# A change to a kernel

A Trainium2 kernel in raw Bass. Each change is traced through the code before it is run; then its result is given, and at the end why.

## The inputs

From the reference program:

~~~python
D_MODEL = 2048
BATCH = 1
SEQ = 256
DEPTH = 2
N_EVEN = (DEPTH + 1) // 2
N_ODD = DEPTH // 2
N_MEM = 256
ROPE_THETA = 500000.0
ROT_FRAC = 4
EPS = 1e-6
Q_BLOCK = 128
MLA_HEADS = 8
MLA_Q_RANK = 512
MLA_KV_RANK = 256
MLA_NOPE = 128
MLA_ROPE = 64
MLA_V = 128
MOBA_HEADS = 8
MOBA_DH = 128
MOBA_BLOCK = 256
MOBA_TOPK = 3
MOBA_QCHUNK = 32
SWA_HEADS = 16
SWA_KV_HEADS = 2
SWA_DH = 64
SWA_WINDOW = 128
DIL_HEADS = 6
DIL_DH = 128
DIL_PATTERNS = ((128, 1), (512, 4), (2048, 16))
MEM_HEADS = 4
MEM_DH = 128
MEMQ_W = MEM_HEADS * MEM_DH
EVEN_VW = MLA_HEADS * MLA_V + MOBA_HEADS * MOBA_DH + MEMQ_W
EVEN_SPLITS = (MLA_Q_RANK, MLA_KV_RANK, MLA_ROPE, 3 * MOBA_HEADS * MOBA_DH, MEMQ_W, EVEN_VW)
EVEN_IN = sum(EVEN_SPLITS)
ODD_VW = SWA_HEADS * SWA_DH + DIL_HEADS * DIL_DH + MEMQ_W
ODD_SPLITS = ((SWA_HEADS + 2 * SWA_KV_HEADS) * SWA_DH, 3 * DIL_HEADS * DIL_DH, MEMQ_W, ODD_VW)
ODD_IN = sum(ODD_SPLITS)
GRID_W = 64
CTX_LEN = 256
N_MIXERS = 2
N_LRU = (DEPTH + 1) // 2
def setup_inputs(seed=0):
    out = dict(first_inputs(seed))
    for name, value in second_inputs(seed + 1).items():
        if name != "x":
            out[name + "_2"] = value
    return out
def setup_inputs(seed=0):
    import zlib
    import numpy as np
    out = dict(_drawn_inputs(seed))
    spreads = {}
    factors = {'ev_norm_g': 8.0,
     'ev_q_norm_g': 8.0,
     'ev_kv_norm_g': 8.0,
     'ev_mem_norm_g': 8.0,
     'od_norm_g': 8.0,
     'od_sinks': 33.362,
     'od_mem_norm_g': 8.0,
     'final_norm_g': 2.807,
     'lru_conv_b_2': 3.117,
     'lru_gate_b_2': 25.695,
     'att_q_norm_2': 8.0,
     'att_k_norm_2': 8.0,
     'att_lambda_2': 6.981,
     'att_subln_2': 4.822}
    for name, (base, spread) in spreads.items():
        noise = np.random.default_rng([zlib.crc32(name.encode()), seed]).standard_normal(out[name].shape)
        drawn = base * np.exp(spread * noise) if base else spread * noise
        out[name] = __import__('jax').numpy.asarray(drawn.astype(out[name].dtype))
    for name, factor in factors.items():
        out[name] = (out[name] * factor).astype(out[name].dtype)
    return out
~~~

## The kernel

This version passes the check below. Parts that the changes do not touch are left out, as marked.

~~~python
import math
from contextlib import ExitStack
import numpy as np
import concourse.bass as bass
from concourse import mybir
F32 = mybir.dt.float32
F32R = mybir.dt.float32r
ACT = mybir.ActivationFunctionType
ALU = mybir.AluOpType
AX = mybir.AxisListType.X
P = 128
SEQ = 256
D = 2048
KT = D // P
TT = SEQ // P
EPS = 1e-6
NEG = -1e30
MLA_HEADS, MLA_QR, MLA_KVR, NOPE, ROPE, MLA_DV = 8, 512, 256, 128, 64, 128
# ... lines 19 to 22 left out
EV_CKV = MLA_QR
EV_KPE = EV_CKV + MLA_KVR
EV_LAT = EV_KPE + ROPE
EV_QKV = 0
EV_QM = EV_QKV + 3 * MOBA_HEADS * DH
EV_GATE = EV_QM + MEMW
# ... lines 29 to 38 left out
OD_GATE = OD_QM + MEMW
OD_VW = SWA_HEADS * SWA_DH + DIL_HEADS * DH + MEMW
OD_IN = OD_GATE + OD_VW
EV_QA = EV_QKV
EV_KVA = EV_QA + MLA_HEADS * (NOPE + ROPE)
ATT_HEADS, ATT_DH = 16, 64
GROUPS = 4
LRU_C = 8.0
LAM_INIT = 0.8 - 0.6 * math.exp(-0.3 * 1)
CHUNK = 512
SLOTS = 8
HIS = 4
UNIT = 2 * CHUNK
CONSTS = {}
MASKW = P + SEQ
def _lay_consts():
    at = 0
# ... lines 56 to 62 left out
def shape_constants():
    out = np.zeros((P, NCONST), np.float32)
    def put(name, a):
        at, width = CONSTS[name]
# ... lines 67 to 84 left out
    def mask(times):
        bias = np.where(times > 0, np.log(np.maximum(times, 1).astype(np.float64)), NEG).astype(np.float32)
# ... lines 87 to 101 left out
VEC_AT = {}
for _t, _tile in enumerate(VECTORS):
    _row = 0
    for _name, _, _n in _tile:
        VEC_AT[_name] = VEC_COL[_t] + _row
# ... lines 107 to 126 left out
MOBA = Heads("moba", "plain", EV_QKV, EV_QKV + 1024, EV_QKV + 2048, EV_GATE + EV_Y_B * P, EV_Y_B, "causal", SC128)
MLA = Heads("mla", "mla", EV_QA, EV_KVA, EV_KVA + NOPE, EV_GATE, 0, "causal", (NOPE + ROPE) ** -0.5)
# ... lines 129 to 137 stand in the diff
        self.even = heads in (MEM_EV, MOBA, MLA)
MOD_UNITS = iter(range(8 * N_MOD))
# ... lines 140 to 149 left out
def lay_turns(first, plan, units):
    turns, at = [], 0
    for j, (heads, i, counts, pairs) in enumerate(plan):
        gaps = []
        for count, p in zip(counts, pairs):
            gaps.append(with_mod(units[at:at + count], p))
            at += count
        turns.append(Turn(first + j, heads, i, gaps))
    assert at == len(units)
    return turns
def chunk_units(stage, chunks, per=8):
# ... lines 161 to 168 left out
MLA_TURNS = lay_turns(6, [(MLA, 0, (1, 2, 1, 0), (0, 0, 0, 0)), (MLA, 1, (1, 2, 1, 0), (0, 0, 0, 0)), (MLA, 2, (1, 1, 1, 0), (0, 0, 0, 0)),
# ... lines 170 to 172 left out
OUT_MID = with_mod(OUT_C1[4:] + [("ev_out", 10 * c + u) for c in range(2) for u in range(4)] + [("ev_out", u) for u in range(20, 32)], 8)
OUT_LAST = with_mod([("ev_out", 38), ("ev_out", 39)], 1)
# ... lines 175 to 183 stand in the diff
def _queue(units):
    RING.extend(units)
for _stage in ("mkv0", "mkv1", "ev_a"):
    _queue(chunk_units(_stage, range(2)))
_queue(EV_FIRST)
# ... lines 189 to 201 left out
_queue(OD_FIRST)
_queue(OD_SECOND)
_queue(OD_THIRD)
for _turn in OD_TURNS:
    for _gap in _turn.gaps:
# ... lines 207 to 213 stand in the diff
LO_BY = []
def shared_lo(name, u):
    return u % 2 == 1 and (name == "lru_out" and u >= 32 or name == "att_in" and u < 16)
SPLIT_BEFORE = []
# ... lines 218 to 224 stand in the diff
    LO_BY.append((_pool, _made[_pool]))
# ... lines 226 to 231 stand in the diff
def units_of(stage):
    return CHUNK_UNITS.get(stage, 8)
def multiplied(stage, c):
    return max(POS[stage, u] for u in range(c * units_of(stage), (c + 1) * units_of(stage))) + 1
# ... lines 236 to 241 left out
BANKS = {}
# ... lines 243 to 284 left out
YT = [("ev", p, 4 + j % 4) for j, p in enumerate((8, 9))] + [("ev", p, 2 + p % 2) for p in (4, 5, 6, 7)] + [("ev", p, 6 + p % 2) for p in range(4)] \
# ... lines 286 to 292 left out
def build(nc, t, consts, out):
    ctx = ExitStack()
    with ctx:
        def sb(name, shape, dtype=F32, owner=ctx):
            return owner.enter_context(nc.sbuf_tensor(name, shape, dtype))
        def sem(name):
            return ctx.enter_context(nc.semaphore(name))
        PS = ctx.enter_context(nc.psum_tensor("ps", [P, 8, CHUNK], F32))
        X = sb("x_res", [P, TT, D])
# ... lines 302 to 308 stand in the diff
        HS = sb("head_stats", [P, 2, 16])
        SC = sb("scalars", [P, 512])
        with ExitStack() as as_landed:
            RA = sb("ring", [P, SLOTS, UNIT], owner=as_landed)
        WL = sb("ring_lo", [P, SLOTS, UNIT], F32R)
        WH = sb("ring_hi", [P, HIS, UNIT], F32R)
# ... lines 315 to 326 left out
        BUF = sb("second_block", [P, 17536])
        FTH = sb("features_hi", [P, KT, 2 * SEQ], F32R)
        FTL = sb("features_lo", [P, KT, 2 * SEQ], F32R)
        def raw(U, n=UNIT):
            return RA[:, U % SLOTS, 0:n]
        def high(U, n=UNIT):
            return WH[:, SPLIT_BEFORE[U] % HIS, 0:n]
        def low(U, n=UNIT):
            return WL[:, U % SLOTS, 0:n]
        def const(name):
            at, width = CONSTS[name]
# ... lines 338 to 342 left out
        def at(v, i=None, per=0):
            return v if i is None else i * per + v
# ... lines 345 to 350 left out
        ident = const("ident")
        SUBG, QG, KG, SINK = BC[:, 0:128], BC[:, 128:192], BC[:, 192:256], BC[:, 256:272]
        MKV = MKVB[:].rearrange("p (l t c) -> p l t c", l=2, t=TT)
        HE = HB[:, 0:TT * EV_W].rearrange("p (t c) -> p t c", c=EV_W)
        HO = HB[:, 0:TT * OD_IN].rearrange("p (t c) -> p t c", c=OD_IN)
        MEMX = MEMB[:].rearrange("p (t d) -> p t d", t=TT)
        GR = GRB[:].rearrange("p (v c) -> p v c", c=P)
        HQ = AR[:, 0:TT * EV_LAT].rearrange("p (t c) -> p t c", c=EV_LAT)
# ... lines 359 to 367 left out
        S = a_s.rearrange("p (a c) -> p a c", a=2)
# ... lines 369 to 372 left out
        XN, CN, CX = (BUF[:, j * TT * D:(j + 1) * TT * D].rearrange("p (t d) -> p t d", t=TT) for j in range(3))
# ... lines 374 to 397 left out
        d_qk, d_v, d_g, d_y, d_qkt, d_e, d_pt, d_os = carve(BUF, 0, (3072, 2048, 1024, 4096, 3072, 2048, 1024, 1024))
# ... lines 399 to 401 left out
        DYT = d_y.rearrange("p (k s) -> p k s", s=SEQ)
        DQK = d_qkt.rearrange("p (h c) -> p h c", h=4)
# ... lines 404 to 409 stand in the diff
        DYH, DYL = FTH[:, :, 0:SEQ], FTL[:, :, 0:SEQ]
        s_const, s_consta, s_rows, s_mem, s_x, s_bc, s_ctx, s_fg, s_cx2, s_out = map(sem, (
            "const_loaded", "first_const_loaded", "vector_rows_loaded", "mem_loaded", "x_loaded", "bcast_loaded",
            "ctx_loaded", "final_g_loaded", "ctx_loaded_again", "out_stored"))
        s_w = [sem(f"weights_landed{j}") for j in range(SLOTS)]
        s_hi, s_lo, s_lop, s_wused = map(sem, ("weights_hi", "weights_lo_by_vector", "weights_lo_by_gpsimd", "weight_units_used"))
        s_vt, s_vec, s_cond, s_cs = map(sem, ("vectors_transposed", "vectors_ready", "cond_hi", "cond_ready"))
        s_sq, s_sqc, s_ms, s_rt, s_rs = map(sem, ("squares_summed", "chunk_squares_summed", "mean_square", "root_taken", "rstd_ready"))
        s_xn, s_xt, s_tmp, s_xh, s_xl = map(sem, ("rows_normalized", "rows_transposed", "features_scaled", "features_hi", "features_lo"))
        s_gd, s_ge, s_rh, s_re = map(sem, ("chunk_first_tile_done", "chunk_evicted", "residual_gated", "residual_added"))
        s_rope, s_kpe, s_kpt = map(sem, ("rope_done", "kpe_transposed", "kpe_ready"))
        s_kd, s_kdt, s_kts, s_t1, s_qk, s_sc, s_sm, s_mx, s_ex, s_pt, s_pe, s_o, s_rl, s_ys, s_yt, s_yh, s_ye = map(sem, (
            "swa_keys_doubled", "swa_keys_transposed", "swa_keys_ready", "head_qk_transposed", "head_qk_ready", "head_scores",
            "head_masked", "head_max", "head_exp", "head_p_transposed", "head_p_ready", "head_out", "head_recip", "head_y",
# ... lines 424 to 429 stand in the diff
        SQUARED = np.cumsum([2, 2, 4, 2, 2]).tolist()
        s_gw = [sem(f"gate_weights_landed{b}") for b in range(2)]
        s_cv, s_xc, s_gt, s_sg, s_gs, s_ab, s_w2a, s_w2, s_sqr, s_ix, s_b, s_sn, s_hsum, s_y, s_bv = map(sem, (
            "lru_conv_tap", "lru_conv", "lru_gates", "lru_sigmoids", "lru_silu", "lru_a", "lru_a2", "lru_1ma2", "lru_sqrt",
            "lru_ix", "lru_b", "lru_scan", "lru_sum", "lru_y", "lru_block_vectors"))
        s_yhi, s_ylo = map(sem, ("y_hi", "y_lo"))
        s_dg, s_gb, s_gbe = map(sem, ("gate_diag", "gate_bcast", "gate_bcast_ready"))
        s_dqe, s_dstep, s_tstep, s_pstep, s_dm, s_dp0, s_qn = map(sem, (
            "diff_chunk_evicted", "diff_head_step", "diff_tail_step", "diff_prep_step", "diff_qk_ms", "diff_qk_root", "diff_qk_normal"))
        s_e1, s_e2, s_e3, s_e4, s_e5, s_e8, s_e9, s_e10, s_e11, s_oe = map(sem, (
            "diff_qk_transposed", "diff_qk_ready", "diff_scores", "diff_max", "diff_exp", "diff_weights",
            "diff_w_transposed", "diff_w_ready", "diff_o", "diff_o_ready"))
        s_om, s_or, s_oy, s_dyt, s_dye = map(sem, ("diff_o_ms", "diff_o_root", "diff_y", "diff_y_transposed", "diff_y_ready"))
# ... lines 443 to 447 left out
        OUT_DONE = [max(j for j, unit in enumerate(OUT_UNITS) if unit[0] == c) + 1 for c in range(4)]
        OUT_FILL = ((0, 1), (2,), (3, 4), (5,), (6, 7), (8,), (9, 10), (11,))
        block = ctx.enter_context(nc.Block())
        def landed(U, i=None, per=0):
# ... lines 452 to 457 stand in the diff
        @block.sync
        def _(sp):
            sp.dma_start(CST[:], consts[:, 0:NCONST_ALL]).then_inc(s_const, 16)
            sp.dma_start(MEMX, t["mem"].rearrange("b (t p) d -> p (b t) d", p=P)).then_inc(s_mem, 16)
            for v, tile in enumerate(VECTORS):
                row = 0
                for name, layer, n in tile:
# ... lines 465 to 468 left out
                    sp.dma_start(GR[row:row + n, v, :], src.rearrange("(r c) -> r c", c=P)).then_inc(s_rows, 16)
                    row += n
            def unit(U, w, k0, nk, col, n, i=None, per=0):
# ... lines 472 to 478 stand in the diff
                for u in range(KT // 2):
                    unit(UNIT0[stage] + u, w, u * 2, 2, col0, CHUNK)
                with sp.Fori(1, count) as i:
                    for u in range(KT // 2):
                        unit(UNIT0[stage] + u, w, u * 2, 2, i * CHUNK + col0, CHUNK, i, KT // 2)
# ... lines 484 to 496 left out
            for U, (stage, u) in enumerate(RING[:FIRST_LOOPED]):
                weights(U, stage, u)
                if U == 3:
                    sp.dma_start(X[:], t["x"].rearrange("b (t p) d -> p (b t) d", p=P)).then_inc(s_x, 16)
                    sp.dma_start(CSTA[:], consts[:, NCONST_ALL:NCONST]).then_inc(s_consta, 16)
            gwv = t["lru_gate_w_2"][0].rearrange("d g n c e -> c d g n e")
            lw = t["lru_w_in_2"][0]
            def lru_units(i):
                loop = i is not None
                for b in range(2):
# ... lines 507 to 511 left out
                    if loop:
                        sp.wait_ge(s_gt, i * 2 + b - 1)
                    else:
                        sp.wait_ge(s_xn, 1)
                    for d in range(2):
                        for g in range(2):
                            sp.dma_start(GW[:, b, d * 2 + g, :], gwv[:, d, g, bass.ds(n, 1), :]).then_inc(s_gw[b], 16)
            lru_units(None)
            with sp.Fori(1, KT // 2) as i:
                lru_units(i)
            chunk_loop("lru_out", t["lru_w_out_2"][0], 0, 4)
            for u in range(KT // 2):
                unit(UNIT0["lru_out"] + 32 + u, t["lru_w_out_2"][0], u * 2, 2, 3 * CHUNK, CHUNK)
# ... lines 525 to 532 stand in the diff
            for j, (c, u) in enumerate(OUT_UNITS[:16]):
                unit(UNIT0["att_out"] + j, t["att_w_out_2"][0], u * 2, 2, c * CHUNK, CHUNK)
            with sp.Fori(2, 4) as i:
                for u in range(8):
                    unit(UNIT0["att_out"] + u, t["att_w_out_2"][0], u * 2, 2, i * CHUNK, CHUNK, i, 8)
            ov = out.rearrange("b (t p) d -> p (b t) d", p=P)
            for c in range(4):
                sp.wait_ge(s_re, RES0["att_out"] + c + 1)
                sp.dma_start(ov[:, :, c * CHUNK:(c + 1) * CHUNK], X[:, :, c * CHUNK:(c + 1) * CHUNK]).then_inc(s_out, 16)
            sp.wait_ge(s_out, 64)
        @block.tensor
        def _(pe):
            def split_ready(U, i=None, per=0):
# ... lines 546 to 551 stand in the diff
                    if hold is not None and m in hold:
                        pe.wait_ge(*hold[m])
                    for k in range(k0, k0 + nk):
                        xh, xl = x(k, m)
                        for j, (a, w) in enumerate(((xh, wh), (xh, wl), (xl, wh))):
# ... lines 557 to 563 stand in the diff
                    multiply(UNIT0[stage] + c * units + u, 2 * u, min(2, kt - 2 * u), kt, n, tiles, x, i, per)
            def xt(k, m):
                cols = slice(k * SEQ + m * P, k * SEQ + (m + 1) * P)
                return ATH[:, cols], ATL[:, cols]
            def project(stage, u, x=xt):
                c, j = divmod(u, units_of(stage))
                hold = {m: (s_ge, bank_free(stage, c, m)) for m in range(TT) if bank_free(stage, c, m)} if j == 0 else None
                k0, kt = {"uq": (KT, 4), "ukv": (KT + 4, 2)}.get(stage, (0, KT))
                tiles = [(m, BANKS[stage, c][m]) for m in range(TT)]
# ... lines 573 to 577 left out
            def out_of_even(u):
                c, j = divmod(u, 10)
                banks = ((0, 1), (4, 5), (2, 6), (0, 1))[c]
                hold = {8: {m: (s_ge, evicted("ev_b", 8)) for m in range(TT)}, 20: {m: (s_ye, 10) for m in range(TT)},
# ... lines 582 to 604 left out
            def fill_mod(u):
# ... lines 606 to 609 left out
                pe.wait_ge(s_w[U % SLOTS], landed(U))
# ... lines 611 to 614 left out
                mm.then_inc(s_wused, 1)
            def sum_mod(m, bank=MB):
                pe.wait_ge(s_mods, m + 1)
                if m:
# ... lines 619 to 625 stand in the diff
                bank = YT[j][2]
                H, gate = (HE, EV_GATE) if layer == "ev" else (HO, OD_GATE)
                before = [e for e in range(j) if YT[e][2] == bank]
                if before:
                    pe.wait_ge(s_ye, before[-1] + 1)
# ... lines 631 to 645 left out
            def head_turn(turn):
                h, i, n0 = turn.heads, turn.i, 2 * turn.number
                H = HE if turn.even else HO
# ... lines 649 to 658 left out
                for a in range(1 if h.pair else 2):
# ... lines 660 to 662 left out
                    if not h.pair:
                        for tt in range(TT):
                            k = h.k + (2 * i + a) * kv_width
                            rows = H[:, tt, k:k + P] if h.mem is None else MKV[:, h.mem, tt, k:k + P]
# ... lines 667 to 704 left out
                for a in range(2):
                    pe.wait_ge(s_pe, n0 + a + 1)
                    v = h.v if h.pair else h.v + (2 * i + a) * kv_width
                    for tt in range(TT):
                        kts = [kt for kt, t_ in h.blocks if t_ == tt]
                        for kt in kts:
                            rows = H[:, kt, v:v + w] if h.mem is None else MKV[:, h.mem, kt, v:v + w]
# ... lines 712 to 814 left out
            def od_out(u):
                c, j = divmod(u, 9)
                hold = None
                if u == 0:
                    hold = {1: (s_ge, evicted("od_c", 0))}
                elif j == 0:
                    hold = {m: (s_re, RES0["od_out"] + c - 1) for m in range(TT)} if c >= 2 else {0: (s_ye, len(YT)), 1: (s_modd, N_MOD)}
# ... lines 822 to 914 left out
            def ft(k, m):
# ... lines 916 to 933 left out
            def lat_normal(j):
                pe.wait_ge(s_re, RES0["lru_out"] + 3)
                pe.wait_ge(s_xn, 3 + j // 4)
# ... lines 937 to 943 left out
            def att_unit(i, u):
                part, v = divmod(u, 8)
                hold = None
                first = isinstance(i, int) and i < 0
                if part == 0:
                    tiles = [(2, 2), (3, 3)]
                    if v == 0:
                        wait(s_e2, i * 4 + 4)
                elif part == 1:
                    tiles = [(m, m) for m in range(4)]
                    if v == 0:
                        hold = {0: (s_re, RES0["att_out"]) if first else (s_dqe, i * 4 + 4), 2: (s_dqe, i * 4 + 5)}
                elif part == 2:
                    tiles = [(m, 4 + m) for m in range(4)]
                    if v == 0 and not first:
                        hold = {0: (s_e5, i * 8 + 8), 2: (s_e10, i * 8 + 8), 3: (s_oe, i * 8 + 8)}
                else:
                    tiles = [(2, 0), (3, 1)]
# ... lines 962 to 970 stand in the diff
                    wait(s_dye, i + 1)
                else:
                    pe.wait_ge(s_e2, i * 4 + (4 + j))
                for kt in range(4):
                    pe.transpose(PS[:, 2, kt * P:(kt + 1) * P], RQK[:, kt, j * P:(j + 1) * P], ident)
# ... lines 976 to 997 left out
            def weights_values(i, s):
# ... lines 999 to 1001 left out
                j = s // 2
# ... lines 1003 to 1008 stand in the diff
                for j in range(4):
                    for tt in range(TT):
                        col = (j % 2 * TT + tt) * P
                        mm = pe.transpose(PS[:, bank + j // 2, col:col + P], OS[:, tt, j * P:(j + 1) * P], ident)
# ... lines 1013 to 1026 left out
            for u in range(8):
                if u == 0:
                    pe.wait_ge(s_re, RES0["att_out"] - 1)
                pe.wait_ge(s_xl, lat + u + 1)
                att_unit(-1, u)
                if u == 4:
                    pe.wait_ge(s_xn, 5)
# ... lines 1034 to 1060 left out
            for s in range(8):
                if s < 7:
                    scores(last, s + 1)
                for j in OUT_FILL[s]:
                    if j == OUT_AHEAD:
                        pe.wait_ge(s_dqe, 4 * GROUPS)
# ... lines 1067 to 1074 left out
            pe.wait_ge(s_oe, 8 * GROUPS)
            y_transposes(last, 6)
            for j in range(2 * OUT_AHEAD, len(OUT_UNITS)):
                c, u = OUT_UNITS[j]
                if c >= 2 and u == 0:
                    pe.wait_ge(s_re, RES0["att_out"] + c - 1)
                out_unit(j)
        @block.scalar
        def _(act):
# ... lines 1084 to 1088 left out
            def hi(U, n=UNIT, i=None, per=0):
                act.wait_ge(s_w[U % SLOTS], landed(U, i, per))
                if SPLIT_BEFORE[U] >= HIS:
                    act.wait_ge(s_wused, at(SPLIT_UNITS[SPLIT_BEFORE[U] - HIS] + 1, i, per))
# ... lines 1093 to 1099 stand in the diff
                    U = SPLIT_UNITS[s]
                    hi(U, unit_width(*RING[U]))
                made[0] = max(made[0], end)
            def squares(r, rows, junk):
                for j, row in enumerate(rows):
                    if SQUARED[r] - len(rows) + j:
                        act.wait_ge(s_sq, SQUARED[r] - len(rows) + j)
                    act.activation(junk[:, 0:row.shape[-1]], row, ACT.Square, accum_out=ST[:, r, j:j + 1]).then_inc(s_sq, 1)
            sums = [0]
            def chunk_squares(tiles, sums_of, c, junk):
                for tt in range(TT):
                    if sums[0]:
                        act.wait_ge(s_sqc, sums[0])
                    act.activation(junk, tiles[:, tt, c * CHUNK:(c + 1) * CHUNK], ACT.Square, accum_out=sums_of[:, tt, c:c + 1]).then_inc(s_sqc, 1)
# ... lines 1114 to 1129 left out
            def evict(stage, c):
# ... lines 1131 to 1133 left out
                if stage in ("mkv0", "mkv1"):
                    rows = MKV[:, 0 if stage == "mkv0" else 1]
                elif stage == "ev_a":
                    rows, cols, n = HQ, slice(EV_CKV, EV_LAT) if c else slice(0, MLA_QR), EV_LAT - EV_CKV if c else MLA_QR
                elif stage == "ev_b":
                    rows, silu = HE, c >= EV_GATE // CHUNK
                elif stage == "uq":
                    rows, cols = HE, slice(EV_QA + c * CHUNK, EV_QA + (c + 1) * CHUNK)
                elif stage == "ukv":
                    rows, j0, cols = HE, 2, slice(EV_KVA + c * CHUNK, EV_KVA + (c + 1) * CHUNK)
                elif stage == "od_b":
                    rows, silu = HO, c >= OD_GATE // CHUNK
                else:
                    rows, silu, n, cols = HO, True, OD_IN % CHUNK, slice(OD_IN // CHUNK * CHUNK, OD_IN)
# ... lines 1148 to 1383 left out
            for u, behind in LAT_BEHIND.items():
# ... lines 1385 to 1388 left out
                else:
                    his("att_in", [u - 4])
            act.wait_ge(s_re, RES0["lru_out"] + 5)
            chunk_squares(CX, SQC, 3, BUF[:, 7680:8192])
            his("att_in", [4])
# ... lines 1394 to 1403 stand in the diff
            def exponentials(i, s, ahead=0):
                act.wait_ge(s_e4, i * 8 + (8 * ahead + s + 1))
                for c in range(2):
                    ins = act.activation(DE[:, s % 2, c, :], PS[:, 4 + c, :], ACT.Exp, bias=NM[:, s % 2, c:c + 1],
# ... lines 1408 to 1483 left out
                gate_rows_out(G_ATT, j, 4 + j % 2)
# ... lines 1485 to 1492 stand in the diff
            def link(ins):
                steps[0] += 1
# ... lines 1495 to 1507 stand in the diff
                    U = SPLIT_UNITS[s]
                    lo(U, unit_width(*RING[U]))
# ... lines 1510 to 1517 left out
            def mean_square_of_chunks(r, sums_of, summed):
                dve.wait_ge(s_sqc, summed)
                link(dve.tensor_reduce(ST[:, r, 0:TT], sums_of, AX, ALU.add))
                dve.tensor_scalar(ST[:, r, 0:TT], ST[:, r, 0:TT], 1.0 / D, EPS, ALU.mult, ALU.add).then_inc(s_ms, 1)
# ... lines 1522 to 1536 left out
            def rope(name, x, table, rot, lead):
                tab = const(table).rearrange("p (t z c) -> p t z c", t=TT, z=2)
                half = rot // 2
# ... lines 1540 to 1542 left out
                def part(v, first, end):
# ... lines 1544 to 1557 left out
            def residual_add(stage, c):
                dve.wait_ge(s_wused, multiplied(stage, c))
                for m in range(TT):
                    x = X[:, m, c * CHUNK:(c + 1) * CHUNK]
                    bank = 4 + m if (stage, c) == ("ev_out", 1) else 2 * (c % 2) + m if stage == "od_out" else ((0, 1), None, (2, 6), (0, 1))[c][m]
# ... lines 1563 to 1574 left out
            def ropes_behind(stage, u):
                heads = lambda H, first, end, c: (lambda tt: H[:, tt, first:end].rearrange("p (h c) -> p h c", c=c))
                if (stage, u) in (("ev_b", 8 * 4 + 1), ("ev_b", 8 * 5 + 1)):
                    half = u // 8 - 4
# ... lines 1579 to 1612 left out
            def head_turn(turn):
                h, i, n0 = turn.heads, turn.i, 2 * turn.number
                H = HE if turn.even else HO
# ... lines 1616 to 1652 left out
                for a in range(2):
                    dve.wait_ge(s_o, n0 + a + 1)
                    if h.pair:
                        dve.tensor_tensor(out=LS[:, a, :], in0=LS[:, a, :], in1=ES[:, a, :], op=ALU.add).then_inc(s_l2, 1)
# ... lines 1657 to 1673 left out
            dve.wait_ge(s_vt, 1)
            for v, rows in enumerate(VEC_ROWS):
# ... lines 1676 to 1682 stand in the diff
            x_lo = lambda j: ATL[:, j * 2 * SEQ:(j + 1) * 2 * SEQ]
            mem_hi = lambda j: M1H[:, j * 2 * SEQ:(j + 1) * 2 * SEQ]
# ... lines 1685 to 1698 left out
            dve.tensor_reduce(SC[:, 64:66], LVP.rearrange("p (z c) -> p z c", z=2), AX, ALU.add).then_inc(s_lam, 1)
# ... lines 1700 to 1710 left out
            y, z, z2, acc = SC[:, 0:32], SC[:, 68:100], SC[:, 100:132], SC[:, 132:164]
# ... lines 1712 to 1805 left out
            part = lambda T, c: (lambda j: T[:, 2 * j:2 * j + 2, c * SEQ:(c + 1) * SEQ])
# ... lines 1807 to 1926 left out
            def lru_residual(c, first=0, count=4, again=0):
                tiles = [CX[:, 0, :], CX[:, 1, :], X[:, 0, :], X[:, 1, :]][first:first + count]
# ... lines 1929 to 1963 left out
            def linker(s, i, per):
                done = [0]
                def link(ins):
                    done[0] += 1
                    ins.then_inc(s, 1)
                    dve.wait_ge(s, i * per + done[0])
# ... lines 1970 to 1978 stand in the diff
            def combine(i, s, link):
# ... lines 1980 to 1983 left out
                link(dve.tensor_scalar(DE[:, a, 1, :], DE[:, a, 1, :], RL[:, a, 1:2], None, ALU.mult))
                dve.scalar_tensor_tensor(out=DE[:, a, 0, :], in0=DE[:, a, 0, :], scalar=RL[:, a, 0:1], in1=DE[:, a, 1, :],
# ... lines 1986 to 1991 stand in the diff
            def outputs_square(i, link):
                dve.wait_ge(s_oe, i * 8 + 8)
                link(dve.tensor_tensor(out=DSQ[:, 0:1024], in0=oflat, in1=oflat, op=ALU.mult))
                link(dve.tensor_reduce(DS8, DSQ[:, 0:1024].rearrange("p (g c) -> p g c", c=P), AX, ALU.add))
                dve.tensor_scalar(DS8, DS8, 1.0 / P, EPS, ALU.mult, ALU.add).then_inc(s_om, 1)
# ... lines 1997 to 2004 left out
            def qk_square(i, link):
# ... lines 2006 to 2008 left out
                dve.tensor_scalar(DS48, DS48, 1.0 / ATT_DH, EPS, ALU.mult, ALU.add).then_inc(s_dm, 1)
# ... lines 2010 to 2030 left out
            def projections_behind(i, heads, tail=False):
# ... lines 2032 to 2039 left out
                att_lo(i, [22])
                link, done = linker(s_pstep, i + 1, PER_PREP)
                qk_square(i, link)
# ... lines 2043 to 2048 stand in the diff
                qk_rotate(3, link)
                att_lo(i, [26])
                qk_rotate(4, link)
                att_lo(i, [27])
                qk_rotate(5, link)
# ... lines 2054 to 2059 stand in the diff
                    if j == 2:
                        maxima(i, 0, 1)
# ... lines 2062 to 2072 stand in the diff
                for s in range(8):
                    combine(i, s, link)
                    if s < 7:
# ... lines 2076 to 2081 stand in the diff
                heads_behind(i)
            heads_behind(GROUPS - 2, True)
            last = GROUPS - 1
            link, done = linker(s_dstep, last, PER_HEADS)
            for s in range(8):
# ... lines 2087 to 2091 left out
                if s == 2:
                    dve.wait_ge(s_e2, 4 * GROUPS)
# ... lines 2094 to 2113 left out
        def _(pool):
            def weights_lo(U, i=None):
                pool.wait_ge(s_hi, at(SPLIT_BEFORE[U] + 1, i, 8))
                pool.tensor_tensor(out=low(U), in0=raw(U), in1=high(U).bitcast(F32),
                                   op=ALU.subtract).then_inc(s_lop, 1)
# ... lines 2119 to 2123 left out
            def block_vectors(b, n):
                pool.tensor_copy(BV[:, b, :], LTAB[:, n, :] if isinstance(n, int) else LTAB[:, bass.ds(n, 1), :].squeeze(1)).then_inc(s_bv, 1)
            def lru_ix(b, i=None):
                pool.wait_ge(s_sg, at(b + 2, i, 2))
# ... lines 2128 to 2144 left out
            with pool.Fori(0, KT // 2 - 1) as i:
                for b in range(2):
                    lru_ix(b, i)
                    for u in range(4):
                        weights_lo(UNIT0["lru_in"] + 4 * b + 8 + u, i)
                    pool.wait_ge(s_y, i * 2 + (b + 3))
                    block_vectors(b, i * 2 + (b + 2))
            lru_ix(KT - 2)
# ... lines 2153 to 2159 stand in the diff
        "lru_conv_b_2", "lru_gate_w_2", "lru_gate_b_2", "lru_lambda_2", "lru_w_out_2", "att_w_in_2", "att_q_norm_2",
        "att_k_norm_2", "att_lambda_2", "att_subln_2", "att_w_out_2")
# ... lines 2162 to 2175 left out
~~~

## The check

Each version is built for the chip and then run in the instruction-level simulator with its race detector on. The run must end, and the outputs must be finite and agree with the reference within bounds. A version can fail by a data race, a semaphore race, a deadlock, NaN or inf, wrong values, a read of memory that it has not written, or a refusal by the build. The simulator fills memory that was never written with NaN and refuses most reads of bytes that still belong to an earlier tile.

## Change 1, to the kernel above

~~~diff
--- before.py
+++ after.py
@@ -129,9 +129,9 @@
 SWA = [Heads(f"swa{j}", "swa", 512 * j, j, OD_VC + 64 * j, OD_GATE + 512 * j, 4 * j, "swa", SC64, sink=8 * j) for j in range(2)]
 DIL = Heads("dil", "plain", OD_QD, OD_KD, OD_VD, OD_GATE + OD_Y_D * P, OD_Y_D, "dil", SC128)
 MEM_OD = Heads("mem_od", "plain", OD_QM, 0, MEMW, OD_GATE + OD_Y_M * P, OD_Y_M, None, SC128, mem=1)
-N_MOD = 24
+N_MOD = 20
 MODS_OF_EVEN = 12
-MOD_CHUNK = [(0, m) for m in range(10)] + [(1, 11)] + [(1, m) for m in range(11)] + [(0, 10), (0, 11)]
+MOD_CHUNK = [(0, m) for m in range(12)] + [(1, m) for m in range(8)]
 class Turn:
     def __init__(self, number, heads, i, gaps):
         self.number, self.heads, self.i, self.gaps = number, heads, i, gaps
@@ -175,9 +175,9 @@
 OD_FIRST = with_mod(chunk_units("od_b", [0])[2:], 2)
 OD_SECOND = with_mod(chunk_units("od_b", [2]), 2)
 OD_THIRD = with_mod(chunk_units("od_b", [8]), 3)
-OD_TURNS = lay_turns(10, [(SWA[j], i, (1, 3, 2, 1), (0, 2, 1, 1)) for j in range(2) for i in range(4)]
-                     + [(DIL, 0, (1, 3, 1, 1), (0, 2, 1, 1)), (DIL, 1, (1, 2, 1, 1), (0, 2, 1, 1)), (DIL, 2, (1, 2, 1, 1), (0, 2, 1, 1)),
-                        (MEM_OD, 0, (1, 1, 1, 1), (0, 2, 1, 1)), (MEM_OD, 1, (1, 2, 1, 0), (0, 0, 0, 0))],
+OD_TURNS = lay_turns(10, [(SWA[j], i, (1, 3, 2, 1), (0, 1, 1, 1)) for j in range(2) for i in range(4)]
+                     + [(DIL, 0, (1, 3, 1, 1), (0, 1, 1, 0)), (DIL, 1, (1, 2, 1, 1), (0, 1, 1, 0)), (DIL, 2, (1, 2, 1, 1), (0, 1, 1, 0)),
+                        (MEM_OD, 0, (1, 1, 1, 1), (0, 1, 1, 0)), (MEM_OD, 1, (1, 2, 1, 0), (0, 0, 0, 0))],
                      chunk_units("od_b", OD_FILL) + chunk_units("od_c", [0]))
 assert next(MOD_UNITS, None) is None
 RING = []
@@ -207,7 +207,10 @@
         _queue(_gap)
 FIRST_LOOPED = len(RING) + 36
 for _stage, _n in (("od_out", 36), ("lru_in", 64), ("lru_out", 40), ("att_in", 128), ("att_out", 32)):
-    _queue([(_stage, u) for u in range(_n)])
+    for _u in range(_n):
+        _queue([(_stage, _u)])
+        if _stage == "att_in" and _u % 4 == 3:
+            _queue([("gate_mod", _u // 4)])
 POS = {unit: at for at, unit in enumerate(RING)}
 assert len(POS) == len(RING)
 UNIT0 = {stage: POS[stage, 0] for stage in ("od_out", "lru_in", "lru_out", "att_in", "att_out")}
@@ -218,7 +221,7 @@
 _made = [0, 0]
 for _name, _u in RING:
     SPLIT_BEFORE.append(sum(_made))
-    if _name == "mod":
+    if _name in ("mod", "gate_mod"):
         LO_BY.append(None)
         continue
     _pool = _name == "lru_in" or shared_lo(_name, _u)
@@ -226,6 +229,13 @@
     _made[_pool] += 1
 SPLIT_UNITS = [U for U, by in enumerate(LO_BY) if by is not None]
 AHEAD = 5
+ATT_RING, ATT_SPLIT = 40, 32
+GATE_TAKEN = 3
+def att_at(i, u):
+    n = ATT_SPLIT * ((i if isinstance(i, int) else 0) + 1) + u
+    return POS["att_in", n] if n < ATT_SPLIT * GROUPS else POS["att_out", n - ATT_SPLIT * GROUPS]
+def used_by(U):
+    return 2 if U + 1 < len(RING) and RING[U + 1][0] == "gate_mod" else 1
 def split_behind(U):
     return min(SPLIT_BEFORE[U + 1] + HIS, SPLIT_BEFORE[U + AHEAD + 1])
 CHUNK_UNITS = {"uq": 2, "ukv": 1, "ev_out": 10, "od_out": 9}
@@ -302,7 +312,7 @@
         CST = sb("consts", [P, NCONST_ALL])
         GT = sb("vectors_t", [P, VEC_COL[-1]])
         CS = sb("cond_t", [P, 2 * KT + 32])
-        SEL = sb("row_sums", [P, 2])
+        SEL = sb("row_sums", [P, 3])
         MODT = sb("mod_t", [P, 2, 48, 2])
         BC = sb("bcast", [P, 272])
         ST = sb("stats", [P, 9, 4])
@@ -404,6 +414,7 @@
         DE = d_e.rearrange("p (a c s) -> p a c s", a=2, c=2)
         DPT = d_pt.rearrange("p (a c) -> p a c", a=2)
         OS = d_os.rearrange("p (t c) -> p t c", t=TT)
+        GACC = d_y[:, 3 * 1024:4096].rearrange("p (b n) -> p b n", b=2)
         DSQ = BUF[:, 13312:16384]
         DT1, DT2 = d_qkt[:, 0:512], d_qkt[:, 512:1024]
         DS48, DS8 = SC[:, 0:48], SC[:, 48:56]
@@ -424,6 +435,7 @@
             "y_pair_transposed", "y_pair_hi", "y_pair_lo"))
         s_sk, s_sk2, s_l2 = map(sem, ("sink_shifted", "sink_max", "sink_added"))
         s_mods, s_modt, s_modd, s_msc = map(sem, ("mod_rows_ready", "mod_summed", "mod_ready", "mod_scale_ready"))
+        s_gm = sem("gate_mod_step")
         s_dve = sem("vector_step")
         s_lam, s_exl, s_ltab, s_xg, s_xn0, s_xn1 = map(sem, (
             "lru_decay_ready", "lru_exp_ready", "lru_table_ready", "x_times_final_g", "rows0_chunk_normalized", "rows1_chunk_normalized"))
@@ -452,6 +464,7 @@
             return at(16 * (U // SLOTS + 1), i, 16 * per // SLOTS)
         def lo_made(U, i=None, per=0, turns=0):
             pool, before = LO_BY[U]
+            per = ATT_SPLIT if per == ATT_RING else per
             return s_lop if pool else s_lo, at(before + 1 - turns * per, i, per)
         def raw_free(U, i=None, per=0, turns=0):
             return s_wused, at(U + 1 - turns * per, i, per)
@@ -472,7 +485,8 @@
                 dst = raw(U, nk * n).rearrange("p (k n) -> p k n", k=nk)
                 cols = col if i is None else sp.snap(col)
                 if U + per >= SLOTS:
-                    sp.wait_ge(*raw_free(U + per - SLOTS, i, per, 1 if per else 0))
+                    back = U + per - SLOTS
+                    sp.wait_ge(*raw_free(back + (GATE_TAKEN if RING[back][0] == "gate_mod" else 0), i, per, 1 if per else 0))
                 src = w.rearrange("(k p) n -> p k n", p=P)[:, k0:k0 + nk, bass.ds(cols, n)]
                 sp.dma_start(dst, src).then_inc(s_w[U % SLOTS], 16)
             def chunk_loop(stage, w, col0, count):
@@ -525,8 +539,12 @@
             def att_units(i=None):
                 for j in range(4):
                     for u in range(8):
-                        unit(UNIT0["att_in"] + j * 8 + u, t["att_w_in_2"][0], u * 2, 2, j * D if i is None else i * CHUNK + j * D,
-                             CHUNK, i, 32)
+                        n = j * 8 + u
+                        unit(POS["att_in", n], t["att_w_in_2"][0], u * 2, 2, j * D if i is None else i * CHUNK + j * D,
+                             CHUNK, i, ATT_RING)
+                        if n % 4 == 3:
+                            unit(POS["gate_mod", n // 4], t["mod_w_2"][1], n // 4 * 2, 2, 2 * D if i is None else i * CHUNK + 2 * D,
+                                 CHUNK, i, ATT_RING)
             att_units()
             with sp.Fori(1, GROUPS) as i:
                 att_units(i)
@@ -546,6 +564,9 @@
                 pe.wait_ge(*lo_made(U, i, per))
             def multiply(U, k0, nk, kt, n, tiles, x, i=None, per=0, hold=None, order=None, tile_done=None):
                 split_ready(U, i, per)
+                stage, g = RING[U - GATE_TAKEN] if U >= GATE_TAKEN else (None, 0)
+                if stage == "gate_mod":
+                    pe.wait_ge(s_gm, at(2 * g + 2, i, 16))
                 k_first, k_last = order or (0, kt - 1)
                 wh, wl = (w.rearrange("p (k n) -> p k n", k=nk) for w in (high(U, nk * n), low(U, nk * n)))
                 for m, bank in tiles:
@@ -557,7 +578,7 @@
                             mm = pe.matmul(PS[:, bank, 0:n], a, w[:, k - k0, :], start=(k == k_first and j == 0), stop=(k == k_last and j == 2))
                     if tile_done is not None and m == tiles[0][0]:
                         mm.then_inc(tile_done, 1)
-                mm.then_inc(s_wused, 1)
+                mm.then_inc(s_wused, used_by(U))
             def product(stage, c, kt, n, tiles, x, i=None, per=0):
                 units = -(-kt // 2)
                 for u in range(units):
@@ -619,7 +640,7 @@
                     pe.wait_ge(s_modd, m)
                 rows = MODS_EV if m < MODS_OF_EVEN else MODS_OD
                 for j in range(4):
-                    mm = pe.matmul(PS[:, bank, 2 * j:2 * j + 2], rows[:, j * P:(j + 1) * P], SEL[:], start=True, stop=True)
+                    mm = pe.matmul(PS[:, bank, 2 * j:2 * j + 2], rows[:, j * P:(j + 1) * P], SEL[:, 0:2], start=True, stop=True)
                 mm.then_inc(s_modt, 1)
             def y_transposes_of(layer, p):
                 j = YT_AT[layer, p]
@@ -962,9 +983,9 @@
                     if v == 0:
                         pe.wait_ge(s_dqe, i * 4 + 6)
                 if isinstance(i, int):
-                    multiply(UNIT0["att_in"] + 32 * (i + 1) + u, 2 * v, 2, KT, CHUNK, tiles, ft, hold=hold)
+                    multiply(att_at(i, u), 2 * v, 2, KT, CHUNK, tiles, ft, hold=hold)
                 else:
-                    multiply(UNIT0["att_in"] + 32 + u, 2 * v, 2, KT, CHUNK, tiles, ft, i, 32, hold)
+                    multiply(att_at(i, u), 2 * v, 2, KT, CHUNK, tiles, ft, i, ATT_RING, hold)
             def qk_transposes(i, j):
                 if j == 0:
                     pe.wait_ge(s_qn, i + 2)
@@ -1003,6 +1024,12 @@
                 for kt in range(4):
                     mm = pe.matmul(PS[:, 7, 0:P], DPT[:, s % 2, kt * P:(kt + 1) * P], RV[:, kt, j * P:(j + 1) * P],
                                    start=(kt == 0), stop=(kt == 3))
+                if s == 1:
+                    pe.wait_ge(s_gm, i * 16 + 16)
+                    for k in range(4):
+                        for half in range(2):
+                            mm = pe.matmul(PS[:, 7, 2 * P + k:2 * P + k + 1], GACC[:, half, k * P:(k + 1) * P], SEL[:, 2:3],
+                                           start=(half == 0), stop=(half == 1))
                 mm.then_inc(s_e11, 1)
             def y_transposes(i, bank):
                 pe.wait_ge(s_oy, i + 1)
@@ -1093,7 +1120,7 @@
                 act.copy(high(U, n), raw(U, n)).then_inc(s_hi, 1)
             def his(stage, units, n=UNIT, i=None, per=0):
                 for u in units:
-                    hi(UNIT0[stage] + u, n, i, per)
+                    hi(UNIT0[stage] + u if i is not None else POS[stage, u], n, i, per)
             made = [0]
             def hi_to(end):
                 for s in range(made[0], end):
@@ -1394,10 +1421,12 @@
             root(8, 2)
             def att_hi(i, units):
                 for u in units:
-                    hi(UNIT0["att_in"] + 32 + u if not isinstance(i, int) else UNIT0["att_in"] + 32 * (i + 1) + u, UNIT,
-                       None if isinstance(i, int) else i, 32)
+                    hi(att_at(i, u), UNIT, None if isinstance(i, int) else i, ATT_RING)
             def take_chunk(i, part, dest, tiles, bank, silu=False):
-                act.wait_ge(s_wused, i * 32 + (UNIT0["att_in"] + 32 + 8 * part + 8))
+                if isinstance(i, int):
+                    act.wait_ge(s_wused, att_at(i, 8 * part + 7) + 1)
+                else:
+                    act.wait_ge(s_wused, i * ATT_RING + (att_at(i, 8 * part + 7) + 1))
                 for m in range(tiles):
                     ins = act.activation(dest[:, m, :], PS[:, bank + m, :], ACT.Silu) if silu else act.copy(dest[:, m, :], PS[:, bank + m, :])
                 ins.then_inc(s_dqe, 1)
@@ -1485,8 +1514,8 @@
             outputs_out(last, 6)
             act.wait_ge(s_dye, GROUPS)
             y_hi(2 * OUT_AHEAD, KT - 2 * OUT_AHEAD, DYH, DYT)
-            with act.Fori(2, 4) as i:
-                his("att_out", range(8), i=i, per=8)
+            with act.Fori(0, 2) as i:
+                his("att_out", range(16, 24), i=i, per=8)
         @block.vector
         def _(dve):
             steps = [0]
@@ -1495,13 +1524,14 @@
                 ins.then_inc(s_dve, 1)
                 dve.wait_ge(s_dve, steps[0])
             def lo(U, n=UNIT, i=None, per=0):
-                dve.wait_ge(s_hi, at(SPLIT_BEFORE[U] + 1, i, per))
+                dve.wait_ge(s_hi, at(SPLIT_BEFORE[U] + 1, i, ATT_SPLIT if per == ATT_RING else per))
                 dve.tensor_tensor(out=low(U, n), in0=raw(U, n), in1=high(U, n).bitcast(F32),
                                   op=ALU.subtract).then_inc(s_lo, 1)
             def los(stage, units, n=UNIT, i=None, per=0):
                 for u in units:
-                    if i is not None or not LO_BY[UNIT0[stage] + u][0]:
-                        lo(UNIT0[stage] + u, n, i, per)
+                    U = UNIT0[stage] + u if i is not None else POS[stage, u]
+                    if i is not None or not LO_BY[U][0]:
+                        lo(U, n, i, per)
             made = [0]
             def lo_to(end):
                 for s in range(made[0], end):
@@ -1676,7 +1706,8 @@
                 dve.tensor_copy(GT[:, VEC_COL[v]:VEC_COL[v] + rows], PS[:, 0, v * P:v * P + rows]).then_inc(s_vec, 1)
             dve.memset(CS[:], 0.0).then_inc(s_cond, 1)
             dve.wait_ge(s_const, 16)
-            dve.tensor_reduce(SEL[:], ident.rearrange("p (g w) -> p w g", g=4)[:, 0:2, :], AX, ALU.add)
+            dve.tensor_reduce(SEL[:, 0:2], ident.rearrange("p (g w) -> p w g", g=4)[:, 0:2, :], AX, ALU.add)
+            dve.memset(SEL[:, 2:3], 1.0)
             dve.wait_ge(s_vec, 4)
             lo_to(4)
             x_hi = lambda j: ATH[:, j * 2 * SEQ:(j + 1) * 2 * SEQ]
@@ -1970,9 +2001,32 @@
                 return link, done
             def att_lo(i, units):
                 for u in units:
-                    U = UNIT0["att_in"] + 32 + u if not isinstance(i, int) else UNIT0["att_in"] + 32 * (i + 1) + u
+                    U = att_at(i, u)
                     if not LO_BY[U][0]:
-                        lo(U, UNIT, None if isinstance(i, int) else i, 32)
+                        lo(U, UNIT, None if isinstance(i, int) else i, ATT_RING)
+            def gate_mod(i, g):
+                fixed = isinstance(i, int)
+                U = POS["gate_mod", 8 * (i + 1 if fixed else 1) + g]
+                if fixed:
+                    dve.wait_ge(s_w[U % SLOTS], landed(U))
+                else:
+                    dve.wait_ge(s_w[U % SLOTS], landed(U, i, ATT_RING))
+                for k in range(2 * g, 2 * g + 2):
+                    rows, by = raw(U)[:, k % 2 * CHUNK:(k % 2 + 1) * CHUNK], CS[:, 2 * k:2 * k + 1]
+                    acc, before = GACC[:, k % 2, :], 16 * (i + 1) + k if fixed else i * 16 + (16 + k)
+                    if k < 2:
+                        ins = dve.tensor_scalar(acc, rows, by, None, ALU.mult)
+                    else:
+                        dve.wait_ge(s_gm, before - 1)
+                        ins = dve.scalar_tensor_tensor(out=acc, in0=rows, scalar=by, in1=acc, op0=ALU.mult, op1=ALU.add)
+                    ins.then_inc(s_gm, 1)
+            def gate_columns(i):
+                first = VEC_AT["mod_b_2"] + 48 + 2 * KT
+                if isinstance(i, int):
+                    dest, bias = MODT[:, 1, 2 * KT + 4 * i:2 * KT + 4 * i + 4, 0], GT[:, first + 4 * i:first + 4 * i + 4]
+                else:
+                    dest, bias = MODT[:, 1, bass.ds(i * 4 + 2 * KT, 4), 0], GT[:, bass.ds(i * 4 + first, 4)]
+                dve.tensor_tensor(out=dest, in0=PS[:, 7, 2 * P:2 * P + 4], in1=bias, op=ALU.add)
             def maxima(i, s, ahead=0):
                 dve.wait_ge(s_e3, i * 8 + (8 * ahead + s + 1))
                 dve.tensor_reduce(NM[:, s % 2, :], PS[:, 4:6, :], AX, ALU.max, negate=True).then_inc(s_e4, 1)
@@ -1986,6 +2040,8 @@
                                          op0=ALU.mult, op1=ALU.add).then_inc(s_e8, 1)
             def output(i, s):
                 dve.wait_ge(s_e11, i * 8 + (s + 1))
+                if s == 1:
+                    gate_columns(i)
                 dve.tensor_copy(OS[:, s % 2, s // 2 * P:(s // 2 + 1) * P], PS[:, 7, 0:P]).then_inc(s_oe, 1)
             oflat = OS[:].rearrange("p t c -> p (t c)")
             oh = oflat.rearrange("p (g c) -> p g c", c=P)
@@ -2043,6 +2099,7 @@
                 att_lo(i, [23])
                 qk_normalize(i, link)
                 att_lo(i, [24])
+                gate_mod(i, 4)
                 qk_gain(link)
                 att_lo(i, [25])
                 qk_rotate(2, link)
@@ -2054,6 +2111,8 @@
                 assert done[0] == PER_PREP
                 for u in range(28, 32):
                     att_lo(i, [u])
+                    if u in (28, 31):
+                        gate_mod(i, 5 + (u == 31))
                     if tail:
                         y_lo(2 * (u - 28), 2, DYH, DYL, DYT, KT)
                 for j in range(4):
@@ -2062,11 +2121,18 @@
                     att_lo(i, [32 + j])
                     if tail and j < 2:
                         y_lo(8 + 2 * j, 2, DYH, DYL, DYT, KT)
+                gate_mod(i, 7)
             att_lo(-1, range(5, 8))
+            dve.wait_ge(s_xn, 5)
+            gate_mod(-1, 0)
             for j in range(4):
                 att_lo(-1, [8 + j])
                 split_features(part(FTH, 0), part(FTL, 0), TMP_B, 2 * j, 2)
-            att_lo(-1, range(12, 20))
+            gate_mod(-1, 1)
+            att_lo(-1, range(12, 16))
+            gate_mod(-1, 2)
+            att_lo(-1, range(16, 20))
+            gate_mod(-1, 3)
             projections_behind(-1, False)
             def heads_behind(i, tail=False):
                 link, done = linker(s_dstep, i, PER_HEADS)
@@ -2076,6 +2142,8 @@
                         maxima(i, s + 1)
                     att_lo(i, [2 * s + 4, 2 * s + 5])
                     output(i, s)
+                    if s % 2:
+                        gate_mod(i, s // 2)
                 assert done[0] == PER_HEADS
                 projections_behind(i, True, tail)
             with dve.Fori(0, GROUPS - 2) as i:
@@ -2153,7 +2221,7 @@
             lru_ix(KT - 1)
             for stage, units in (("lru_out", range(33, 40, 2)), ("att_in", range(1, 16, 2))):
                 for u in units:
-                    weights_lo(UNIT0[stage] + u)
+                    weights_lo(POS[stage, u])
 _INS = ("x", "mem", "ev_norm_g", "ev_w_in", "ev_q_norm_g", "ev_w_uq", "ev_kv_norm_g", "ev_w_ukv", "ev_mem_norm_g",
         "ev_w_mem_kv", "ev_w_out", "od_norm_g", "od_w_in", "od_sinks", "od_mem_norm_g", "od_w_mem_kv", "od_w_out",
         "final_norm_g", "c_2", "ctx_2", "c_ctx_2", "mod_w_2", "mod_b_2", "norm_g_2", "lru_w_in_2", "lru_conv_w_2",
~~~

### Trace

1. The hunks, in order.
   - `N_MOD` goes from 24 to 20, and `MOD_CHUNK` drops layer 1's chunks 8..11.
   - `OD_TURNS` gets smaller mod pairs.
   - `RING` gains a `gate_mod` unit after every fourth `att_in` unit. `LO_BY` is None for it.
   - `ATT_RING`=40, `ATT_SPLIT`=32, `GATE_TAKEN`, `att_at` and `used_by` are new.
   - `SEL` gets a third column. `GACC` lies in `d_y[:, 3072:4096]`. `s_gm` is new.
   - `lo_made`, `unit`, `att_units`, `multiply` and `sum_mod` change indices and waits.
   - `weights_values` gains eight matmuls into bank 7, columns 256..259.
   - `his`, `att_hi`, `take_chunk`, the last ACT loop, `lo`, `los` and `att_lo` are re-indexed.
   - DVE gains the memset of `SEL[:, 2:3]`, `gate_mod`, `gate_columns` and their calls. Pool indexes through `POS`.

2. Mod unit count. `MOD_UNITS` yields 8*20=160, which is 32 fewer. The pairs fall by 1 in 8 SWA turns, 2 in three DIL turns and 2 in MEM 0: 8+6+2=16 pairs, or 32 units if a pair is two. That agrees with `assert next(MOD_UNITS, None) is None`. `MOD_CHUNK` has 12+8=20 entries, and 12 of them are even. The removed chunks (1,8..11) are columns 32..47 of layer 1, exactly the `2 * KT + 4 * i` that `gate_columns` writes for i=0..3.

3. Ring periods. One group is 32+8=40 positions, and 40 mod `SLOTS` is 0, so raw and low slots repeat. High slots go by split count, 32 mod 4 = 0. `landed` adds 16*40/8=80 per trip, which is right for five fills of each slot. `lo` and `lo_made` convert 40 to 32 for split counts. In the looped groups every `att_in` unit is split by DVE, so 32 is right there as well.

4. Does `s_wused` still equal the ring position? The unit before a gate increments by `used_by(U)`=2, so the count steps past the gate. `att_in` 3 at base+3 leaves base+5, and `take_chunk` waits for `att_at(i, 8*part+7)+1`, one short of the full value; either is met by that same increment. Is an increment of 2 on a matmul allowed? The Trainium skill says that compute semaphores increment by 1, while the language text says they can; no printed line shows a refusal. It remains a risk.

5. Could the gate's slot be refilled while DVE still reads it? The gate at base+4 shares a slot with base+12. The refill adds `GATE_TAKEN` and so waits for `s_wused` >= base+8, made by position base+7 (unit 6). There `RING[U - GATE_TAKEN]` is the gate, and `multiply` first waits `s_gm` >= 2*0+2, that is, both reads. Later trips add 16. For the last gate, g=31, `att_out` 2 waits 64, the total of 4*16. Closed.

6. The first `att_units()` has i None and per 40, so `back` is U+32. Its gate test sees the periodic ring rather than the `lru_out` units actually before it. Base+2 waits for base-2, stricter than base-5, and base+7 waits for base+3, met by units 0..2, already loaded ahead of it. The extra waits ask only for earlier work. `att_out` 7 has back = the last gate and waits for base_out+3, units 0..2. No cycle.

7. Does PE's wait on `s_gm` form a loop with DVE? Unit 4q+6 waits for gate q. `lo(v)` needs unit v-4 through `hi`, so gate q must come before `lo(4q+10)`.
   - Preamble: gates 0..3 follow lo 6, 10, 14, 19; the limits are 10, 14, 18, 22.
   - Heads: the same limits, after lo `2*s+5` at s=1,3,5,7.
   - Projections: gate 4 follows lo 24 (limit 26), gate 5 lo 28 (30), gate 6 lo 31 (34), gate 7 lo 35 (38).
   
   All hold. PE's `weights_values` at s=1 of group i needs 16*(i+1), ended by gate 7 of the projections before that group's heads. DVE is ahead of it.

8. `GACC` ordering. For k>=2 DVE waits `before - 1`, which is the increment made at k-2 on the same half: for i=-1, k=2 waits 1. k<2 overwrites what PE read; `gate_mod(i, 0)` comes after `output(i, 1)`, whose `s_e11` wait is carried by the last new matmul. Closed both ways.

9. Who owns those bytes otherwise? `d_y` starts at 3072+2048+1024=6144, so `GACC` is BUF 9216..10240. `CX` is 8192..12288, and XN and CN end at 8192. `dve.wait_ge(s_xn, 5)` precedes the first gate, and PE uses the same value before its context work; the normalising lines are left out, but the names put the normalised rows in CN, outside `GACC`. `TMP_B`'s place is left out too. `DYT` has 256 columns per k, so `GACC` is k=12..15, the last group's rows. These are written after head step 6 or later, past the final gate read at s=1. `DSQ` starts at 13312.

10. Bank 7. The output group in columns 0..127 stops before the new ones start. The Trainium skill says that a start clears bits over the whole bank, not data, so columns 0..127 survive. Each k runs start then stop before the next k. DVE reads columns 256..259 after `s_e11` and before the copy that raises `s_oe`; part 2's hold on bank 7 is `s_oe`. `SEL[:, 2:3]` is memset early, far ahead of the `s_gm` chain.

11. Operands. `tensor_tensor` takes one PSUM input and one SBUF input, the output is fp32 SBUF, and `by` is [P,1]. GT's layer 1 rows start at +48, which fits 48 rows per layer; the `VECTORS` line is left out. The readers of the att gate are left out; the printed tail's `if s == 2` and `gate_rows_out` suggest reads after s=1, with links between.

12. The tail. ACT's `Fori(0, 2)` over units 16..23 gives the same units as 2..3 over 0..7, but the unit four splits back is now in `att_out`, so no gate offset enters. Pool's `POS` list reaches `att_in` 1..15 odd only. `los` also avoids None entries.

13. No printed line yields a fault. The riskiest new access is DVE's write of `GACC` over the old `CX`, closed by `dve.wait_ge(s_xn, 5)`; the slot reuse is closed by the `s_gm` wait in `multiply`. What remains is the increment of 2 and the unseen lines. The forecast is a pass.

Verdict before the run: it passes the check (chance of passing: 71 in 100).

### Result

The version passed the check. It also gave the right result on a Trainium2 chip.

## Why change 1 passed

A near version failed with a data race:

~~~text
RaceCondition: Single-core race (core 0)
READ(ring_hi) without proper synchronization with prior op WRITE(ring_hi) which is Activation instruction #1430, but this READ is only synchronized with Activation instructions through #1427.
Prior Instruction I-15515 : ACT TensorCopy wait:S[weight_units_used]>=R[Activation_tmp_15512] out=[dt.float32r@ring_hi_set+2048:[[4096, 128], [1, 1024]]] in=[dt.float32@ring_set+6144:[[8192, 128], [1, 1024]]]  update:S[weights_hi]++1
[cut]
~~~

From that version to this one:

~~~diff
--- before.py
+++ after.py
@@ -1515,6 +1515,6 @@
             act.wait_ge(s_dye, GROUPS)
             y_hi(2 * OUT_AHEAD, KT - 2 * OUT_AHEAD, DYH, DYT)
-            with act.Fori(2, 4) as i:
-                his("att_out", range(8), i=i, per=8)
+            with act.Fori(0, 2) as i:
+                his("att_out", range(16, 24), i=i, per=8)
         @block.vector
         def _(dve):
~~~

The place most easily broken is ACT's refill of a high-weight slot in the looped `att_out` units.

`hi` waits for `s_wused` to reach `SPLIT_UNITS[SPLIT_BEFORE[U] - HIS] + 1`, moved by `i * per`. That is sound only if the base unit and the unit four splits back move together in ring positions.

Let `att_out` 0 stand at B. The last gate is at B-1, so `att_in` 124..127 stand at B-5..B-2. In the near version, `Fori(2, 4)` with `range(8)` takes its base from those units. For `att_out` 16 the wait is B-4+16 = B+12. The old user of that slot is `att_out` 12 at B+12, whose matmuls leave B+13. Units 0 to 3 of each trip are one short, so ACT may overwrite a slot that PE still reads.

The message fits: an ACT copy into `ring_hi`, waiting on `weight_units_used`, unordered with a read. That the read is the matmul of the unit four splits back is likely; it is not named.

`his("att_out", range(16, 24), i=i, per=8)` puts unit and predecessor both in `att_out`, so `att_out` 16 waits B+13. The rule comes from the code.

The trace in hindsight. Step 12 decided it: "the unit four splits back is now in `att_out`, so no gate offset enters" is exactly what the near version lacks. Step 13 named `GACC` over the old `CX` as riskiest, while the near run failed in `ring_hi`. 

Recounted and right: 16 pairs, 80 per trip, the waits base+8, base-2 and B+3, the total of 64, and `GACC` at 9216..10240.

The result settles step 4's doubt: an increment of 2 on a matmul builds and runs, also on the chip, although the Trainium skill says 1. Step 9 rested on left-out normalising and `TMP_B` lines, step 11 on the left-out `VECTORS` and gate readers; the pass showed no fault there.

To carry over. When units that skip a stage are put into a shared ring, recompute each looped wait that takes its base from an earlier unit: the base and its predecessor must move together in ring positions, or the loop's stride can leave the wait short.
